# Expert gate-table build: how the high and low weight products are combined for the odd batches, on the tensor and vector engines

A Trainium2 kernel in raw Bass, reviewed for correctness before it was run.

## The reference

~~~python
import jax
import jax.numpy as jnp
from jax import lax
import numpy as np
D_MODEL = 1024
BATCH = 1
SEQ = 256
DEPTH = 2
HGRN_HEADS = 4
HGRN_DIM = 128
HGRN_WIDTH = HGRN_HEADS * HGRN_DIM
RET_HEADS = 4
RET_DIM = 128
RET_WIDTH = RET_HEADS * RET_DIM
SWA_Q_HEADS = 8
SWA_KV_HEADS = 2
SWA_DIM = 64
SWA_Q_WIDTH = SWA_Q_HEADS * SWA_DIM
SWA_KV_WIDTH = SWA_KV_HEADS * SWA_DIM
WINDOW = 128
SWA_BLOCK = 128
N_BRANCHES = 3
CHUNK = 64
ROPE_THETA = 10000.0
N_MEM = 256
X_HEADS = 4
X_DIM = D_MODEL // X_HEADS
PEER_HEADS = 8
PEER_N_KEYS = 128
PEER_N_EXPERTS = PEER_N_KEYS * PEER_N_KEYS
PEER_TOPK = 16
PEER_QDIM = 256
PEER_HALF = PEER_QDIM // 2
PEER_TOK_BLOCK = 128
EPS = 1e-6
NEG_BIG = -1e30
TINY = 1e-30
IN_SIZES = (HGRN_WIDTH,) * 4 + (RET_WIDTH,) * 4 + (SWA_Q_WIDTH, SWA_KV_WIDTH, SWA_KV_WIDTH, N_BRANCHES * D_MODEL)
IN_COLS = int(sum(IN_SIZES))
IN_SPLITS = tuple(int(c) for c in np.cumsum(IN_SIZES)[:-1])
kernel_name = 'hybrid_hgrn2_retnet_swa_peer'
def rmsnorm(x, g):
    xf = x.astype(jnp.float32)
    y = xf * lax.rsqrt(jnp.mean(xf * xf, axis=-1, keepdims=True) + EPS)
    if g is not None:
        y = y * g.astype(jnp.float32)
    return y.astype(x.dtype)
def rope(a, pos, inv_freq):
    ang = pos.astype(jnp.float32)[:, :, None, None] * inv_freq
    cos, sin = jnp.cos(ang), jnp.sin(ang)
    a1, a2 = jnp.split(a.astype(jnp.float32), 2, axis=-1)
    return jnp.concatenate([a1 * cos - a2 * sin, a2 * cos + a1 * sin], axis=-1).astype(a.dtype)
def split_heads(a, n):
    return a.reshape(a.shape[0], a.shape[1], n, -1)
def bhtd(a):
    return jnp.swapaxes(a, 1, 2)
def to_chunks(a):
    b, h, t, d = a.shape
    return jnp.moveaxis(a.reshape(b, h, t // CHUNK, CHUNK, d), 2, 0)
def from_chunks(a):
    n, b, h, c, d = a.shape
    return jnp.moveaxis(a, 0, 2).reshape(b, h, n * c, d)
def hgrn2_chunkwise(q, k, v, log_f):
    f32 = jnp.float32
    b, h, t, dk = q.shape
    dv = v.shape[-1]
    causal = jnp.tril(jnp.ones((CHUNK, CHUNK), dtype=bool))[:, :, None]
    def step(state, inp):
        qc, kc, vc, gc = inp
        cum = jnp.cumsum(gc, axis=2)
        o_inter = jnp.einsum('bhtk,bhkv->bhtv', qc * jnp.exp(cum), state)
        rel = jnp.where(causal, cum[:, :, :, None, :] - cum[:, :, None, :, :], NEG_BIG)
        scores = jnp.einsum('bhtk,bhsk,bhtsk->bhts', qc, kc, jnp.exp(rel))
        o = o_inter + jnp.einsum('bhts,bhsv->bhtv', scores, vc)
        last = cum[:, :, -1:, :]
        state = jnp.exp(last[:, :, 0, :, None]) * state + jnp.einsum('bhsk,bhsv->bhkv', kc * jnp.exp(last - cum), vc)
        return state, o
    s0 = jnp.zeros((b, h, dk, dv), f32)
    xs = tuple(to_chunks(a.astype(f32)) for a in (q, k, v, log_f))
    _, o = lax.scan(step, s0, xs)
    return from_chunks(o).astype(q.dtype)
def retention_chunkwise(q, k, v, log_gamma):
    f32 = jnp.float32
    b, h, t, dk = q.shape
    dv = v.shape[-1]
    idx = jnp.arange(CHUNK, dtype=f32)
    rel = idx[:, None] - idx[None, :]
    decay = jnp.exp(jnp.where(rel >= 0, log_gamma[:, None, None] * rel, NEG_BIG))
    q_decay = jnp.exp(log_gamma[:, None] * (idx + 1.0))[:, :, None]
    k_decay = jnp.exp(log_gamma[:, None] * (CHUNK - 1.0 - idx))[:, :, None]
    c_decay = jnp.exp(log_gamma * CHUNK)[:, None, None]
    def step(state, inp):
        qc, kc, vc = inp
        o_inter = jnp.einsum('bhtk,bhkv->bhtv', qc, state) * q_decay
        scores = jnp.einsum('bhtk,bhsk->bhts', qc, kc) * decay
        o = o_inter + jnp.einsum('bhts,bhsv->bhtv', scores, vc)
        state = c_decay * state + jnp.einsum('bhsk,bhsv->bhkv', kc * k_decay, vc)
        return state, o
    s0 = jnp.zeros((b, h, dk, dv), f32)
    xs = tuple(to_chunks(a.astype(f32)) for a in (q, k, v))
    _, o = lax.scan(step, s0, xs)
    return from_chunks(o).astype(q.dtype)
def swa_sink_attention(q, k, v, sinks):
    f32 = jnp.float32
    b, hq, t, dh = q.shape
    hkv = k.shape[1]
    g = hq // hkv
    nb = t // SWA_BLOCK
    qb = q.reshape(b, hkv, g, nb, SWA_BLOCK, dh)
    def band(a):
        ab = a.reshape(b, hkv, nb, SWA_BLOCK, dh)
        prev = jnp.pad(ab, ((0, 0), (0, 0), (1, 0), (0, 0), (0, 0)))[:, :, :-1]
        return jnp.concatenate([prev, ab], axis=3)
    kw, vw = band(k), band(v)
    s = jnp.einsum('bhgnqd,bhnkd->bhgnqk', qb, kw).astype(f32) * (dh ** -0.5)
    qi = jnp.arange(SWA_BLOCK)[:, None] + SWA_BLOCK
    ki = jnp.arange(2 * SWA_BLOCK)[None, :]
    rel = qi - ki
    in_window = (rel >= 0) & (rel < WINDOW)
    has_prev = (jnp.arange(nb) > 0)[:, None, None] | (ki >= SWA_BLOCK)[None]
    s = jnp.where(in_window[None] & has_prev, s, NEG_BIG)
    sink = sinks.astype(f32).reshape(1, hkv, g, 1, 1, 1)
    m = jnp.maximum(jnp.max(s, axis=-1, keepdims=True), sink)
    p = jnp.exp(s - m)
    denom = jnp.sum(p, axis=-1, keepdims=True) + jnp.exp(sink - m)
    o = jnp.einsum('bhgnqk,bhnkd->bhgnqd', p / denom, vw.astype(f32))
    return o.reshape(b, hq, t, dh).astype(q.dtype)
def memory_cross_attention(h, m, wq, wk, wv, wo):
    b, t, d = h.shape
    nm = m.shape[1]
    q = (h @ wq).reshape(b, t, X_HEADS, X_DIM)
    k = (m @ wk).reshape(b, nm, X_HEADS, X_DIM)
    v = (m @ wv).reshape(b, nm, X_HEADS, X_DIM)
    s = jnp.einsum('bthd,bmhd->bhtm', q, k).astype(jnp.float32) * (X_DIM ** -0.5)
    p = jax.nn.softmax(s, axis=-1)
    o = jnp.einsum('bhtm,bmhd->bthd', p, v.astype(jnp.float32)).reshape(b, t, d).astype(h.dtype)
    return o @ wo
def peer_ffn(h, wq, sub_keys, u_tab, v_tab):
    f32 = jnp.float32
    b, t, d = h.shape
    q = (h @ wq).reshape(b, t, PEER_HEADS, 2, PEER_HALF)
    s = jnp.einsum('bthpd,phnd->bthpn', q, sub_keys).astype(f32)
    sv, si = lax.top_k(s, PEER_TOPK)
    cand = (sv[..., 0, :, None] + sv[..., 1, None, :]).reshape(b, t, PEER_HEADS, PEER_TOPK * PEER_TOPK)
    cv, ci = lax.top_k(cand, PEER_TOPK)
    e1 = jnp.take_along_axis(si[..., 0, :], ci // PEER_TOPK, axis=-1)
    e2 = jnp.take_along_axis(si[..., 1, :], ci % PEER_TOPK, axis=-1)
    n_blk = (b * t) // PEER_TOK_BLOCK
    n_sel = PEER_HEADS * PEER_TOPK
    idx = (e1 * PEER_N_KEYS + e2).reshape(n_blk, PEER_TOK_BLOCK, n_sel)
    gate = jax.nn.softmax(cv, axis=-1).reshape(n_blk, PEER_TOK_BLOCK, n_sel)
    hb = h.reshape(n_blk, PEER_TOK_BLOCK, d)
    def block(args):
        hh, ii, gg = args
        act = jax.nn.gelu(jnp.einsum('td,ted->te', hh, u_tab[ii]).astype(f32), approximate=False)
        return jnp.einsum('te,ted->td', gg * act, v_tab[ii].astype(f32)).astype(hh.dtype)
    return lax.map(block, (hb, idx, gate)).reshape(b, t, d)
def setup_inputs(seed: int = 0) -> dict:
    key = jax.random.key(seed)
    ks = jax.random.split(key, 24)
    f32 = jnp.float32
    nrm = lambda k, shape, scale: jax.random.normal(k, shape, f32) * scale
    gain = lambda k, shape: 1.0 + 0.02 * jax.random.normal(k, shape, f32)
    offset = jax.random.randint(ks[2], (BATCH, 1), 0, 4096, dtype=jnp.int32)
    positions = offset + jnp.arange(SEQ, dtype=jnp.int32)[None, :]
    return {
        'x': nrm(ks[0], (BATCH, SEQ, D_MODEL), 1.0),
        'mem': nrm(ks[1], (BATCH, N_MEM, D_MODEL), 1.0),
        'positions': positions,
        'ln_mix': gain(ks[3], (DEPTH, D_MODEL)),
        'w_in': nrm(ks[4], (DEPTH, D_MODEL, IN_COLS), D_MODEL ** -0.5),
        'lb_param': nrm(ks[5], (DEPTH, HGRN_WIDTH), 1.0),
        'hgrn_norm': gain(ks[6], (DEPTH, HGRN_WIDTH)),
        'swa_sinks': nrm(ks[7], (DEPTH, SWA_Q_HEADS), 0.5),
        'w_br_hgrn': nrm(ks[8], (DEPTH, HGRN_WIDTH, D_MODEL), HGRN_WIDTH ** -0.5),
        'w_br_ret': nrm(ks[9], (DEPTH, RET_WIDTH, D_MODEL), RET_WIDTH ** -0.5),
        'w_br_swa': nrm(ks[10], (DEPTH, SWA_Q_WIDTH, D_MODEL), SWA_Q_WIDTH ** -0.5),
        'w_out': nrm(ks[11], (DEPTH, D_MODEL, D_MODEL), D_MODEL ** -0.5),
        'ln_xq': gain(ks[12], (DEPTH, D_MODEL)),
        'ln_xkv': gain(ks[13], (DEPTH, D_MODEL)),
        'w_xq': nrm(ks[14], (DEPTH, D_MODEL, D_MODEL), D_MODEL ** -0.5),
        'w_xk': nrm(ks[15], (DEPTH, D_MODEL, D_MODEL), D_MODEL ** -0.5),
        'w_xv': nrm(ks[16], (DEPTH, D_MODEL, D_MODEL), D_MODEL ** -0.5),
        'w_xo': nrm(ks[17], (DEPTH, D_MODEL, D_MODEL), D_MODEL ** -0.5),
        'ln_ffn': gain(ks[18], (DEPTH, D_MODEL)),
        'peer_wq': nrm(ks[19], (DEPTH, D_MODEL, PEER_HEADS * PEER_QDIM), D_MODEL ** -0.5),
        'peer_keys': nrm(ks[20], (DEPTH, 2, PEER_HEADS, PEER_N_KEYS, PEER_HALF), PEER_HALF ** -0.5),
        'peer_u': nrm(ks[21], (DEPTH, PEER_N_EXPERTS, D_MODEL), D_MODEL ** -0.5),
        'peer_v': nrm(ks[22], (DEPTH, PEER_N_EXPERTS, D_MODEL), PEER_HEADS ** -0.5),
        'ln_final': gain(ks[23], (D_MODEL,)),
    }
def reference(x, mem, positions, ln_mix, w_in, lb_param, hgrn_norm, swa_sinks, w_br_hgrn, w_br_ret, w_br_swa, w_out, ln_xq, ln_xkv, w_xq, w_xk, w_xv, w_xo, ln_ffn, peer_wq, peer_keys, peer_u, peer_v, ln_final):
    f32 = jnp.float32
    b, t, d = x.shape
    swa_inv_freq = ROPE_THETA ** (-jnp.arange(0, SWA_DIM, 2, dtype=f32) / SWA_DIM)
    ret_inv_freq = ROPE_THETA ** (-jnp.linspace(0.0, 1.0, RET_DIM // 2, dtype=f32))
    log_gamma = jnp.log(1.0 - 2.0 ** (-5.0 - jnp.arange(RET_HEADS, dtype=f32)))
    lb_sm = jax.nn.softmax(lb_param.astype(f32), axis=0)
    lower = jnp.cumsum(lb_sm, axis=0) - lb_sm[0]
    for l in range(DEPTH):
        h = rmsnorm(x, ln_mix[l])
        (hq, hf, hi, hg, rq, rk, rv, rg, sq, sk, sv, gate_logits) = jnp.split(h @ w_in[l], IN_SPLITS, axis=-1)
        lb = lower[l]
        z = hf.astype(f32)
        f_gate = lb + (1.0 - lb) * jax.nn.sigmoid(z)
        log_f = jnp.log(jnp.maximum(f_gate, TINY))
        k_in = (1.0 - lb) * jax.nn.sigmoid(-z)
        qa = bhtd(split_heads(jax.nn.silu(hq), HGRN_HEADS)) * (HGRN_DIM ** -0.5)
        oa = hgrn2_chunkwise(qa, bhtd(split_heads(k_in, HGRN_HEADS)), bhtd(split_heads(hi, HGRN_HEADS)), bhtd(split_heads(log_f, HGRN_HEADS)))
        oa = rmsnorm(bhtd(oa).reshape(b, t, HGRN_WIDTH), hgrn_norm[l]) * jax.nn.silu(hg)
        y_a = oa @ w_br_hgrn[l]
        qb = bhtd(rope(split_heads(rq, RET_HEADS), positions, ret_inv_freq))
        kb = bhtd(rope(split_heads(rk, RET_HEADS), positions, ret_inv_freq)) * (RET_DIM ** -0.5)
        ob = retention_chunkwise(qb, kb, bhtd(split_heads(rv, RET_HEADS)), log_gamma)
        ob = rmsnorm(bhtd(ob), None).reshape(b, t, RET_WIDTH) * jax.nn.silu(rg)
        y_b = ob @ w_br_ret[l]
        qc = bhtd(rope(split_heads(sq, SWA_Q_HEADS), positions, swa_inv_freq))
        kc = bhtd(rope(split_heads(sk, SWA_KV_HEADS), positions, swa_inv_freq))
        oc = swa_sink_attention(qc, kc, bhtd(split_heads(sv, SWA_KV_HEADS)), swa_sinks[l])
        y_c = bhtd(oc).reshape(b, t, SWA_Q_WIDTH) @ w_br_swa[l]
        gates = jax.nn.sigmoid(gate_logits.reshape(b, t, N_BRANCHES, d))
        mixed = gates[:, :, 0] * y_a + gates[:, :, 1] * y_b + gates[:, :, 2] * y_c
        x = x + mixed @ w_out[l]
        x = x + memory_cross_attention(rmsnorm(x, ln_xq[l]), rmsnorm(mem, ln_xkv[l]), w_xq[l], w_xk[l], w_xv[l], w_xo[l])
        x = x + peer_ffn(rmsnorm(x, ln_ffn[l]), peer_wq[l], peer_keys[l], peer_u[l], peer_v[l])
    return rmsnorm(x, ln_final)
_drawn_inputs = setup_inputs
def setup_inputs(seed=0):
    import zlib
    import numpy as np
    out = dict(_drawn_inputs(seed))
    spreads = {}
    factors = {'swa_sinks': 4.165, 'ln_xq': 3.651, 'ln_xkv': 3.042, 'ln_final': 2.904}
    for name, (base, spread) in spreads.items():
        noise = np.random.default_rng([zlib.crc32(name.encode()), seed]).standard_normal(out[name].shape)
        drawn = base * np.exp(spread * noise) if base else spread * noise
        out[name] = jnp.asarray(drawn.astype(out[name].dtype))
    for name, factor in factors.items():
        out[name] = (out[name] * factor).astype(out[name].dtype)
    return out
~~~

## The kernel before

This version passed the check below.

Parts that the change does not touch are left out, as marked.

~~~python
from contextlib import ExitStack
import numpy as np
import concourse.bass as bass
from concourse import mybir
ALU = mybir.AluOpType
ACT = mybir.ActivationFunctionType
AX = mybir.AxisListType
F32 = mybir.dt.float32
F32R = mybir.dt.float32r
BF16 = mybir.dt.bfloat16
I32 = mybir.dt.int32
U32 = mybir.dt.uint32
P = 128
D = 1024
KC = D // P
T = 256
NT = T // P
DEPTH = 2
EPS = 1e-6
TINY = 1e-30
NEG_BIG = -1e30
HEADS = 4
SWA_DIM = 64
N_MEM = 256
XH = 4
PH = 8
TOPK = 16
NK = 128
SLOTS = 4
AHEAD = 96
BATCH = 4
CHUNK = 16
CHUNKS = T // CHUNK
BATCHES = T // BATCH
GB = 8
PURE = 9
MIXED = 2
ALONE = PURE * SLOTS + 2
WOVEN = 28
TURN = 2 * AHEAD - NK
G_RQ, G_RK, G_RV, G_RG, G_SQ, G_SKV, G_HF, G_HQ, G_HI, G_HG = range(10)
G_GATE = 10
G_BR0, G_LATE, G_BR1, G_BR2 = 15, 16, 17, 18
G_BR = (G_BR0, G_BR1, G_BR2)
G_OUT, G_XK, G_XQ, G_XV, G_XO = 19, 21, 23, 25, 27
G_WQ = 29
G_AHEAD = 33
G_MAIN = G_AHEAD + AHEAD // SLOTS
N_MAIN = (NK - AHEAD) // 2
G_TAIL = G_MAIN + N_MAIN
N_TAIL = AHEAD // SLOTS
GROUPS = G_TAIL + N_TAIL
T_RQ, T_RV, T_RG, T_SQ, T_SKV, T_HF, T_HQ, T_HI, T_HG, T_GATE = 0, 8, 12, 16, 20, 24, 28, 32, 36, 40
T_LATE = 64
T_BR = (60, 68, 72)
T_OUT, T_XK, T_XQ, T_XV, T_XO, T_WQ, TILES = 76, 84, 92, 100, 108, 116, 132
P_RV, P_SV, P_HI, P_XV, PAIRS = 0, 2, 3, 5, 9
SQUARES = KC + KC + KC // 2
GATES_OF = (0, KC, 2 * KC)
LEVELS = (0, 1, 2, 4, 8, 16, 32, 64, 128)
def lay_constants():
# ... lines 62 to 66 left out
    freq = np.stack([np.tile(ret, 2), np.tile(swa, 4)], 1)
# ... lines 68 to 94 left out
def build(nc, a):
    ctx = ExitStack()
    with ctx:
        def sb(name, shape, dt=F32):
            return ctx.enter_context(nc.sbuf_tensor(name, shape, dt))
        sems = {}
        def sem(name):
            if name not in sems:
                sems[name] = ctx.enter_context(nc.semaphore(name))
# ... lines 104 to 109 left out
        with nc.sbuf_tensor("o_r", [P, 6144], F32R) as o_r:
# ... lines 111 to 135 left out
        with nc.sbuf_tensor("arena_r", [P, 27392], F32R) as arena_r:
# ... lines 137 to 225 left out
        bank = ctx.enter_context(nc.psum_tensor("banks", [P, 8, 512], F32))
# ... lines 227 to 239 left out
        def tile_out(n):
            return bank[:, 4 + n % 2, 0:T]
        def table_out(parity):
            return pview(6 - 4 * parity, 2, "p (t u b) -> p t u b", t=BATCH, u=2)
        def batches_of(q):
# ... lines 245 to 256 left out
        def _(sp):
# ... lines 258 to 274 left out
            for l in range(DEPTH):
                def gate_tile(j, parity):
                    sp.wait_ge(sem("multiplied"), l * NK + j * GB - GB)
                    sp.dma_start(gate_tiles[:, parity], a["gates"][:, :, bass.ds(j * GB, GB), :].rearrange("c p b t -> p c b t")
                                 ).then_inc(sem(f"gate{parity}_loaded"), 16)
                def refills(g, slots=range(SLOTS)):
                    for s in slots:
# ... lines 282 to 284 left out
                for parity in range(2):
                    sp.wait_ge(sem(f"gates_kept{parity}"), l * 128 + 144)
                sp.dma_start(gate_tiles[:, 0], a["gates"][:, :, 0:GB, :].rearrange("c p b t -> p c b t")
                             ).then_inc(sem("gate0_loaded"), 16)
# ... lines 289 to 318 left out
        N_CONST = 4 * 16
# ... lines 320 to 330 left out
        def _(pe):
# ... lines 332 to 354 left out
            def folded_sum(n):
                pe.wait_ge(sem("tiles_folded"), n + 1)
                pe.matmul(bank[:, 6, 0:T], ones[:, :], square[:, 0, :], start=True, stop=True).then_inc(sem("summed"), 1)
            for l in range(DEPTH):
                def ev(name, n=1, per=1):
                    pe.wait_ge(sem(name), l * per + n)
                def settle():
                    pe.sem_inc(sem("pe_settled"), 1)
                def wait_tile(g, s):
                    pe.wait_ge(sem(f"low{s}"), l * GROUPS + g + 1)
# ... lines 365 to 368 left out
                def product3(out, lhs, rhs, first, last):
                    pe.matmul(out, lhs[0], rhs[0], start=first, stop=False)
                    pe.matmul(out, lhs[0], rhs[1], start=False, stop=False)
                    return pe.matmul(out, lhs[1], rhs[0], start=False, stop=last)
                def weights(s, k):
                    return [w[:, s, k * P:(k + 1) * P] for w in (w_hi, w_lo)]
                def feature_tile(g, s, n, src, norm=None, pairs=None, parts=None):
                    wait_tile(g, s)
# ... lines 377 to 386 left out
                def token_pair(g, s, n, src):
                    wait_tile(g, s)
                    wait_tile(g, s + 1)
                    for t in range(NT):
                        bank_free(n + t)
                        for k in range(KC):
                            m = product3(tile_out(t).rearrange("p (a n) -> p a n", a=2),
                                         [v[:, k, t * P:(t + 1) * P] for v in src],
                                         [w[:, s:s + 2, k * P:(k + 1) * P] for w in (w_hi, w_lo)], k == 0, k == KC - 1)
                        m.then_inc(sem("token_half") if t == 0 else sem(f"slot{s}_used"), 1)
                def token_group(g, n, src):
                    for s in (0, 2):
# ... lines 399 to 407 left out
                for t in range(2 * SLOTS):
                    feature_tile(G_RQ + t // SLOTS, t % SLOTS, T_RQ + t, u_r, parts=None if t else "u_ready")
                    if t == 0:
                        folded_pairs(l)
# ... lines 412 to 415 left out
                for n, src in enumerate((rq, rk)):
                    for j in range(2):
                        m = pe.matmul(bank[:, 2 * n + j, :], rot[:, 0, :], src[:, 2 * j:2 * j + 2, :],
                                      start=True, stop=True)
                    m.then_inc(sem("ret_rotated"), 1)
                token_group(G_RV, T_RV, hr)
                group(G_RG, T_RG, feature_tile, hr)
                ev("ret_roped")
                for hd in range(HEADS):
                    pe.matmul(bank[:, hd, 0:2 * P], rk[:, hd, 0:P], rq[:, hd, :], start=True, stop=True)
                    m = pe.matmul(bank[:, hd, 2 * P:3 * P], rk[:, hd, P:T], rq[:, hd, P:T], start=True, stop=True)
                m.then_inc(sem("ret_scored"), 1)
                group(G_SQ, T_SQ, feature_tile, hr)
                token_pair(G_SKV, 0, T_SKV, hr)
                feature_tile(G_SKV, 2, T_SKV + 2, hr)
                wait_tile(G_SKV, 3)
                pe.sem_inc(sem("slot3_used"), 1)
                def weighted(values, out0):
                    for hd in range(HEADS):
                        o = pview(out0, 2, "p (h t) -> p h t", h=HEADS)[:, hd, :]
                        v = values[:, :, hd * P:(hd + 1) * P]
                        pe.matmul(o[:, 0:P], v[:, 0, :], st[:, hd, 0:P], start=True, stop=True)
                        pe.matmul(o[:, P:T], v[:, 0, :], st[:, hd, P:2 * P], start=True, stop=False)
                        m = pe.matmul(o[:, P:T], v[:, 1, :], st[:, hd, 2 * P:3 * P], start=False, stop=True)
                    return m
                ev("ret_decayed")
                weighted(rv, 6).then_inc(sem("ret_summed"), 1)
                all_free(T_HF)
                for j in range(2):
                    pe.matmul(bank[:, j, :], rot[:, 1, :], wqk[:, 2 * j:2 * j + 2, :], start=True, stop=True)
                pe.matmul(bank[:, 2, 0:T], rot[:, 1, :], wqk[:, 4, :], start=True, stop=True
                          ).then_inc(sem("win_rotated"), 1)
                group(G_HF, T_HF, feature_tile, hr)
                ev("win_roped")
                ev("ret_squared")
                for j in range(2):
                    m = pe.matmul(bank[:, j, :], ones[:, :], rtmp[:, 2 * j:2 * j + 2, :], start=True, stop=True)
                m.then_inc(sem("ret_normsum"), 1)
                group(G_HQ, T_HQ, feature_tile, hr)
                def window_scores(half):
                    p0 = half * SWA_DIM
                    for j in range(4):
                        q = wqk[p0:p0 + SWA_DIM, j, :]
                        k = wqk[p0:p0 + SWA_DIM, 4, :]
                        pe.matmul(bank[:, j, 0:P], q[:, 0:P], k[:, 0:P], start=True, stop=True)
                        m = pe.matmul(bank[:, j, P:3 * P], q[:, P:T], k, start=True, stop=True)
                    m.then_inc(sem("win_scored"), 1)
                def window_turn(half):
# ... lines 464 to 468 left out
                def window_values(half):
# ... lines 470 to 472 left out
                    for j in range(4):
                        v = wv[:, :, p0:p0 + SWA_DIM]
                        pe.matmul(o[p0:p0 + SWA_DIM, j, 0:P], v[:, 0, :], wpt[:, j, 0:P], start=True, stop=True)
                        pe.matmul(o[p0:p0 + SWA_DIM, j, P:T], v[:, 0, :], wpt[:, j, P:2 * P], start=True, stop=False)
                        m = pe.matmul(o[p0:p0 + SWA_DIM, j, P:T], v[:, 1, :], wpt[:, j, 2 * P:3 * P],
                                      start=False, stop=True)
                    m.then_inc(sem("win_summed"), 1)
                ev("ret_rooted")
# ... lines 481 to 498 left out
                def level(i, left=left, right=right):
                    ev("level_ready", i + 1, 9)
                    for j in range(HEADS * NT):
                        m = pe.matmul(pview(0, 2, "p (j t) -> p j t", j=8)[:, j, :], left[:, j * P:(j + 1) * P],
                                      right[:, j * P:(j + 1) * P], start=True, stop=True)
                    m.then_inc(sem("level_scored"), 1)
                def level_across():
                    ev("level_ready", 9, 9)
                    for hd in range(HEADS):
                        m = pe.matmul(bank[:, 2, hd * P:(hd + 1) * P], left[:, hd * T:hd * T + P],
                                      right[:, hd * T + P:(hd + 1) * T], start=True, stop=True)
                    m.then_inc(sem("level_scored"), 1)
                level(0, kin, qin)
                for q in range(12):
                    feature_tile(G_GATE + 2 + q // SLOTS, q % SLOTS, T_GATE + 8 + q, hr)
                    if q % 3:
                        i = q // 3 * 2 + q % 3
                        if i < 8:
                            level(i)
                        else:
                            level_across()
                def branch_group(b):
# ... lines 521 to 541 left out
                with pe.Fori(0, 2) as i:
                    for s in range(SLOTS):
                        feature_tile(G_OUT + i, s, T_OUT + i * SLOTS + s, hr, pairs=None if s else "mixed_low")
                all_free(T_XK)
                ev("mn_low", KC, KC)
# ... lines 547 to 581 left out
                with pe.Fori(0, 2) as i:
                    for s in range(SLOTS):
                        feature_tile(G_XO + i, s, T_XO + i * SLOTS + s, xo_r, pairs=None if s else "xo_low")
                def key_scores(i, r):
                    pe.wait_ge(sem("bank_free"), l * TILES + T_WQ + (i * 2 + r + 1) * SLOTS + 2)
                    pe.wait_ge(sem("keys_out"), l * 4 + i * 2 + r + 1)
                    for t in range(NT):
                        for k in range(SLOTS):
                            m = pe.matmul(bank[:, 2 * r + t, k * P:(k + 1) * P],
                                          pq[:, r * SLOTS + k, t * P:(t + 1) * P],
                                          keys[:, bass.ds((i * 2 + r) * SLOTS + k, 1), :].rearrange("p a n -> p (a n)"),
                                          start=True, stop=True)
                    m.then_inc(sem("keys_scored"), 1)
                ev("keys_loaded", 16, 16)
                settle()
                for i in range(2):
                    for r in range(2):
                        for k in range(SLOTS):
                            first = (i, r) == (0, 0)
                            feature_tile(G_WQ + i * 2 + r, k, T_WQ + (i * 2 + r) * SLOTS + k, v_r if first else hr,
                                         norm=2 if (i, r, k) == (0, 1, 0) else None, parts="v_ready" if first and k == 0 else None)
                            if first and k == 0:
                                folded_sum(l * 2 + 1)
                            if (r, k) == (1, 1):
                                key_scores(i, 0)
                    key_scores(i, 1)
                def up(g, s, b, parity):
                    wait_tile(g, s)
                    pe.wait_ge(sem("up_free"), l * NK + b + 1)
                    for k in range(KC):
                        m = product3(tile_out(parity), weights(s, k), [v[:, k, :] for v in hr], k == 0, k == KC - 1)
                    m.then_inc(sem(f"slot{s}_used"), 1)
                def up_group(i):
                    for s in range(SLOTS):
                        up(G_AHEAD + i, s, i * SLOTS + s, s)
                settle()
                with pe.Fori(0, PURE) as i:
                    up_group(i)
                def selection_turn(t):
                    ev("selected", t + 1, NT)
                    for n in range(3):
                        m = pe.transpose(bank[:, t, n * P:(n + 1) * P], sel[:, t, n, :], ident[:, :])
                    m.then_inc(sem("sel_turned"), 1)
                ev("keys_out", 6, 4)
                for t in range(NT):
                    up(G_AHEAD + PURE, t, PURE * SLOTS + t, t)
                for t in range(NT):
                    selection_turn(t)
                def spread(j, parity):
                    pe.wait_ge(sem("hot_ready"), l * BATCHES + j + 1)
                    pe.wait_ge(sem("spread_free"), l * BATCHES + j + 1)
                    for t in range(BATCH):
                        m = pe.matmul(table_out(parity)[:, t, :, :], one1[:, parity, t, :], one2[:, parity, t, :, :],
                                      start=True, stop=True)
                    m.then_inc(sem("spread"), 1)
                settle()
                for i in range(MIXED):
                    for q in range(WOVEN):
                        for j in batches_of(q):
                            spread(i * (BATCHES // MIXED) + j, j % 2)
                        up(G_AHEAD + PURE + (q + 2) // SLOTS + i * (WOVEN // SLOTS), (q + 2) % SLOTS,
                           ALONE + q + i * WOVEN, q)
                for q in range(ALONE + MIXED * WOVEN, AHEAD):
                    up(G_AHEAD + q // SLOTS, q % SLOTS, q, q)
                ev("sel_turned_out", 2, 2)
                ev("spread_free", BATCHES + 2, BATCHES)
                for b in range(4):
                    pe.matmul(bank[:, b, :], zeros[:, :], bc(zeros[:, :], 1, 4), start=True, stop=True)
                def down(g, s, n, parity):
                    wait_tile(g, s)
                    pe.wait_ge(sem("gated"), l * NK + n + 1)
                    for t in range(NT):
                        for u, v in ((0, 0), (1, 0), (0, 1)):
                            for half in range(2):
                                m = pe.matmul(bank[:, 2 * t + half, :], gated_r[v][:, parity, t * P:(t + 1) * P],
                                              (w_hi, w_lo)[u][:, s, half * 512:(half + 1) * 512],
                                              start=False, stop=True, skip_group_check=True)
                        m.then_inc(sem(f"slot{s}_used") if t else sem("down_half"), 1)
                settle()
                with pe.Fori(0, N_MAIN) as i:
                    for r in range(2):
                        up(G_MAIN + i, 2 * r, AHEAD + i * 2 + r, r)
                        down(G_MAIN + i, 2 * r + 1, i * 2 + r, r)
                settle()
                with pe.Fori(0, N_TAIL) as i:
                    for s in range(SLOTS):
                        down(G_TAIL + i, s, NK - AHEAD + i * SLOTS + s, s % 2)
                pe.wait_ge(sem("up_free"), l * NK + NK + 2)
                for t in range(NT):
                    for k in range(KC):
                        if k % 4 == 0:
                            ev(f"y_out{t}{k // 4}")
                        m = pe.transpose(bank[:, 4 + k // 2, (k % 2) * T + t * P:(k % 2) * T + (t + 1) * P],
                                         y_rows[:, t, k * P:(k + 1) * P], ident[:, :])
                        if t and k % 2:
                            m.then_inc(sem("y_turned"), 1)
            rms_pairs(DEPTH * SQUARES, 0)
        @block.scalar
        def _(act):
            def high_part(g, s):
                loaded(act, g, s)
                act.activation(w_hi[:, s, :], ring[:, s, :], ACT.Copy).then_inc(sem(f"high{s}"), 1)
            act.sem_inc(sem("bank_free"), 2)
            act.sem_inc(sem("up_free"), 2)
            act.sem_inc(sem("keys_out"), 2)
            act.sem_inc(sem("keys_read"), 2)
            act.sem_inc(sem("spread_free"), 2)
            for parity in range(2):
                act.sem_inc(sem(f"gates_kept{parity}"), 16)
            act.wait_ge(sem("lb_shifted"), 1)
            act.activation(lbp, lower_all[:, :, :], ACT.Exp).then_inc(sem("lb_exp"), 1)
# ... lines 693 to 713 left out
            for l in range(DEPTH):
# ... lines 715 to 752 left out
                def by_feature(dst):
                    return lambda n: dst[:, bass.ds(n, 1), :]
                def evac_pair(g, s, pair, dst, cols=2 * P):
                    ev("token_half", pair + 1, PAIRS)
                    act.activation(dst(0), tile_out(0)[:, 0:cols], ACT.Copy).then_inc(sem("bank_free"), 1)
                    used(act, l * GROUPS + g, s)
                    act.activation(dst(1), tile_out(1)[:, 0:cols], ACT.Copy).then_inc(sem("bank_free"), 1)
                    act.sem_inc(sem(f"slot{s + 1}_used"), 1)
                    high_part(l * GROUPS + g + 1, s)
                    high_part(l * GROUPS + g + 1, s + 1)
# ... lines 763 to 780 left out
                copied(T_SKV + 3)
                act.sem_inc(sem("bank_free"), 1)
                ev("ret_summed")
                ro = pview(6, 2, "p (h t) -> p h t", h=HEADS)
# ... lines 785 to 849 left out
                for q in range(12):
                    if q % 3 != 1:
                        level_exp(q // 3 * 2 + (2 if q % 3 else 1))
                    gate_out(8 + q)
                copied(T_BR[0])
# ... lines 855 to 858 left out
                def gates_on(g0, n):
                    return act.activation(gates[:, g0:g0 + n, :], gates[:, g0:g0 + n, :], ACT.Sigmoid)
                gates_on(GATES_OF[0], KC).then_inc(sem("gates_ready"), 1)
                scores_across()
# ... lines 863 to 887 left out
                def square_of(k, n):
                    act.wait_ge(sem("bank_free"), l * TILES + n + k + 3)
                    act.activation(square[:, k, :] if k else fold, x[:, k, :], ACT.Square).then_inc(sem("squared"), 1)
                for k in range(KC):
                    if k < SLOTS:
# ... lines 893 to 936 left out
                for i in range(2):
# ... lines 938 to 948 left out
                    scores_out(1)
                def gelu(g, s, parity, slot):
                    used(act, l * GROUPS + g, s)
                    act.activation(actv[:, slot, :] if isinstance(slot, int) else
                                   actv[:, bass.ds(slot, 1), :].rearrange("p a t -> p (a t)"),
                                   tile_out(parity), ACT.Gelu).then_inc(sem("up_free"), 1)
                    high_part(l * GROUPS + g + 1, s)
                def gelu_group(i):
# ... lines 957 to 970 left out
                ev("keys_read", 6, 4)
                def spread_out(j, parity, chunk, at):
                    act.wait_ge(sem("spread"), l * BATCHES + j + 3)
                    act.activation(chunk[:, :, at:at + BATCH], table_out(parity).rearrange("p t u b -> p u b t")[:, 0], ACT.Copy
                                   ).then_inc(sem("table_high"), 1)
                per_chunk = CHUNK // BATCH
                def keep_chunk(i, c):
                    act.wait_ge(sem("spread_free"), l * BATCHES + i * (BATCHES // MIXED) + (c + 1) * per_chunk + 2)
                    act.dma_start(a["gates"][bass.ds(i * (CHUNKS // MIXED) + c, 1)].rearrange("c p b t -> (c p) b t"),
                                  stage[:, c % 2]).then_inc(sem(f"gates_kept{c % 2}"), 16)
# ... lines 981 to 994 left out
                for q in range(ALONE + MIXED * WOVEN, AHEAD):
                    gelu(G_AHEAD + q // SLOTS, q % SLOTS, q, q)
                def gated_high(m, parity):
                    act.wait_ge(sem("multiplied"), l * NK + m + 1)
                    act.activation(gated_r[0][:, parity, :], product, ACT.Copy
# ... lines 1000 to 1039 left out
        def _(dve):
# ... lines 1041 to 1106 left out
            for l in range(DEPTH):
# ... lines 1108 to 1180 left out
                def rope(dst, rotated, tmp, n, tiles):
                    link(dve.tensor_tensor(tmp, rotated, bc(sinb[:, n, :], 1, tiles), ALU.mult))
                    link(dve.tensor_tensor(dst, dst, bc(cosb[:, n, :], 1, tiles), ALU.mult))
                    return dve.tensor_tensor(dst, dst, tmp, ALU.add)
                out_of_banks(T_RV)
                ev("trig", 2, 2)
# ... lines 1187 to 1240 left out
                dve.scalar_tensor_tensor(cum, small_f, 1.0, cum, ALU.max, ALU.mult).then_inc(sem("forget"), 1)
                dve.sem_inc(sem("level_ready"), 1)
                def log_sums():
                    ev("log_forget")
# ... lines 1245 to 1248 left out
                def halves(v, m):
                    return v.rearrange("p (b s m) -> p b s m", s=2, m=m)
                def span_of(m):
                    c = halves(cum, m)
                    dve.tensor_tensor(halves(span, m)[:, :, 0, :], bc(c[:, :, 0, m - 1], 2, m), c[:, :, 0, :],
                                      ALU.subtract).then_inc(sem("span_ready"), 1)
                def take_level(i):
                    ev("level_scored", i + 1, 9)
                    if i == 0:
                        return dve.tensor_tensor(st2, scored, bc(bc(ident[:, :], 1, 2), 1, HEADS), ALU.mult)
                    settle()
                    return dve.copy_predicated(st2, bc(bc(level_mask[:, i - 1, :], 1, 2), 1, HEADS), scored)
                def first_span():
                    window_low(0)
# ... lines 1263 to 1270 left out
                for i, m in enumerate(LEVELS):
# ... lines 1272 to 1278 left out
                    link(dve.tensor_tensor(halves(right, m)[:, :, 1, :], halves(qin, m)[:, :, 1, :],
                                           halves(span, m)[:, :, 1, :], ALU.mult))
                    dve.sem_inc(sem("level_ready"), 1)
                    if i < 8:
                        c = halves(cum, m)
                        link(dve.tensor_tensor(c[:, :, 1, :], c[:, :, 1, :], bc(c[:, :, 0, m - 1], 2, m), ALU.add))
                        span_of(2 * m)
                dve.sem_inc(sem("hgrn_scores"), 1)
                def low_mixed(s):
                    low_of(hr[1][:, 2 * s:2 * s + 2, :], mixed_end[s], hr[0][:, 2 * s:2 * s + 2, :],
                           "mixed_high", s + 1, SLOTS, "mixed_low")
                def gate_branch(b, tiles=range(SLOTS)):
                    g0 = GATES_OF[b]
                    ev("gates_ready", b + 1, 3)
                    for s in tiles:
# ... lines 1294 to 1297 left out
                        if b == 0:
                            dve.tensor_tensor(o, y, g, ALU.mult).then_inc(sem("bank_free"), 1)
                        else:
                            dve.tensor_tensor(g, y, g, ALU.mult).then_inc(sem("bank_free"), 1)
                            out_of_banks(T_BR[b] + s + 1)
                            if b == 2:
                                dve.wait_ge(sem("mixed_ready"), l * 2 * SLOTS + s + 1)
                            dve.tensor_tensor(mixed_end[s], mixed_end[s] if b == 2 else o, g, ALU.add).then_inc(sem("mixed_ready"), 1)
                            if b == 2 and s:
                                low_mixed(s - 1)
# ... lines 1308 to 1329 left out
                def fold_tile(n, k):
                    dve.wait_ge(sem("squared"), l * SQUARES + KC // 2 + n * KC + k + 1)
                    if k > 1:
                        dve.wait_ge(sem("tile_added"), (l * 2 + n) * (KC - 2) + k - 1)
                    dve.tensor_tensor(fold if k < KC - 1 else square[:, 0, :], fold, square[:, k, :], ALU.add
                                      ).then_inc(sem("tile_added" if k < KC - 1 else "tiles_folded"), 1)
                for k in range(KC):
                    if k < SLOTS:
# ... lines 1338 to 1389 left out
                def top16(rows, read=None):
# ... lines 1391 to 1401 left out
                    if read:
                        dve.sem_inc(sem(read), 1)
                    settle()
                    every(lambda vals, ids, data, work: dve.max(out=vals[:, 8:16], in_=work))
                    settle()
                    every(lambda vals, ids, data, work: dve.max_index(ids[:, 8:16], vals[:, 8:16], work))
                for q in range(4):
                    ev("keys_out", q + 3, 4)
                    top16([(best[:, t, 2 * q + k // 2, k % 2, :], idx[:, t, 2 * q + k // 2, k % 2, :],
                            kscore[:, q % 2, t, k, :], work[:, t, k, :]) for t in range(NT) for k in range(SLOTS)],
                          "keys_read")
                for t in range(NT):
                    link(dve.tensor_copy(idxb[:, t], idx[:, t]))
                    link(dve.tensor_tensor(cand.rearrange("p h (i j) -> p h i j", i=TOPK),
                                           bc(best[:, t, :, 0, :], 3, TOPK), bc(best[:, t, :, 1, :], 2, TOPK), ALU.add))
                    top16([(cbest[:, t, hd], cidx[:, hd], cand[:, hd], candw[:, hd]) for hd in range(PH)])
                    link(dve.tensor_copy(gsum[:, t], cbest[:, t, :, 0]))
                    dve.tensor_tensor(cbest[:, t], cbest[:, t], bc(gsum[:, t], 2, TOPK), ALU.subtract
                                      ).then_inc(sem("cand_max"), 1)
                    cflat = cidx.rearrange("p h k -> p (h k)")
                    dve.tensor_single_scalar(cij[:, 0, :], cflat, 4, ALU.logical_shift_right)
                    link(dve.tensor_single_scalar(cij[:, 1, :], cflat, 15, ALU.bitwise_and))
                    link(dve.tensor_copy(cijb, cij))
                    for side in range(2):
                        link(dve.tensor_tensor(hot, bc(cijb[:, side, :], 2, TOPK), bc(iota[:, 0:TOPK], 1, P), ALU.is_equal))
                        hot4 = hot.rearrange("p (h k) i -> p h k i", h=PH)
                        link(dve.tensor_tensor(hot4, hot4, bc(idxb[:, t, :, side, :], 2, TOPK), ALU.mult))
                        link(dve.tensor_reduce(sel[:, t, side, :], hot, AX.X, ALU.add))
                        if t == NT - 1:
                            if side == 0:
                                ev("cand_exp")
                                link(dve.tensor_reduce(gsum, cbest, AX.X, ALU.add))
                                link(dve.reciprocal(gsum, gsum))
                            dve.tensor_tensor(sel[:, side, 2, :].rearrange("p (h k) -> p h k", h=PH), cbest[:, side],
                                              bc(gsum[:, side], 2, TOPK), ALU.mult).then_inc(sem("selected"), 1)
                def one_hots(i, j, parity):
                    dve.wait_ge(sem("spread"), l * BATCHES + i * (BATCHES // MIXED) + j + 1)
                    dve.tensor_tensor(one1[:, parity], bc(iota_f[:, :], 1, BATCH),
                                      bc(bank[:, bass.ds(i, 1), j * BATCH:(j + 1) * BATCH].rearrange("p a t -> p (a t)"), 2, P),
                                      ALU.is_equal)
                    for t in range(BATCH):
                        at = bass.ds(i * P + j * BATCH + t, 1)
                        ins = dve.scalar_tensor_tensor(one2[:, parity, t], bc(iota_f[:, :], 1, 2), col2[:, at],
                                                       bank[:, bass.ds(i, 1), :].rearrange(
                                                           "p a (u v t) -> p (a u) v t", u=2, v=2)[
                                                           :, :, 1, j * BATCH + t:j * BATCH + t + 1].to_broadcast([P, 2, P]), ALU.is_equal, ALU.mult)
                    ins.then_inc(sem("hot_ready"), 1)
                per_chunk = CHUNK // BATCH
                def spread_out(i, j, parity):
                    dve.wait_ge(sem("table_high"), l * BATCHES + i * (BATCHES // MIXED) + j + 1)
                    table = table_out(parity).rearrange("p t u b -> p u b t")
                    at = j % per_chunk * BATCH
                    chunk = stage[:, j // per_chunk % 2, :, at:at + BATCH]
                    dve.tensor_tensor(chunk, chunk, table[:, 1], ALU.add).then_inc(sem("spread_free"), 1)
                def low_part(g, s):
                    dve.wait_ge(sem(f"high{s}"), l * GROUPS + g + 1)
                    dve.tensor_tensor(w_lo[:, s, :], ring[:, s, :], w_hi[:, s, :], ALU.subtract
                                      ).then_inc(sem(f"low{s}"), 1)
                settle()
                for i in range(MIXED):
                    dve.wait_ge(sem("sel_turned_out"), l * NT + i + 1)
                    at = bass.ds(i * P, P)
                    w_first, w_whole, w_rest = [bank[:, bass.ds(i, 1), n * P:(n + 1) * P].rearrange("p a t -> p (a t)")
                                                for n in (1, 2, 3)]
                    dve.tensor_tensor(w_rest, w_whole, w_head_r[:, at], ALU.subtract)
                    dve.tensor_copy(w_first, w_head_r[:, at]).then_inc(sem("weights_split"), 1)
                    dve.wait_ge(sem("weights_split"), l * MIXED + i + 1)
                    for q in range(WOVEN):
                        for j in batches_of(q):
                            one_hots(i, j, j % 2)
                            if j > 1:
                                spread_out(i, j - 2, j % 2)
                    for j in range(BATCHES // MIXED - 2, BATCHES // MIXED):
                        spread_out(i, j, j % 2)
                def multiply(m, slot, parity, b):
                    a3 = actv[:, slot, :] if isinstance(slot, int) else \
                        actv[:, bass.ds(slot, 1), :].rearrange("p a t -> p (a t)")
                    if not (isinstance(m, int) and m == 0):
                        dve.wait_ge(sem("gated"), l * NK + m)
                    dve.tensor_tensor(product.rearrange("p (c t) -> p c t", c=CHUNKS),
                                      a3.rearrange("p (c t) -> p c t", c=CHUNKS), gate_tiles[:, parity, :, b, :], ALU.mult
                                      ).then_inc(sem("multiplied"), 1)
                def gated_low(m, parity):
                    dve.wait_ge(sem("gated_high"), l * NK + m + 1)
                    dve.tensor_tensor(gated_r[1][:, parity, :], product, gated_r[0][:, parity, :],
                                      ALU.subtract).then_inc(sem("gated"), 1)
                settle()
                low_part(G_MAIN, 0)
                low_part(G_MAIN, 1)
                dve.wait_ge(sem("up_free"), l * NK + AHEAD + 2)
                ev("gate0_loaded", 16, 128)
                multiply(0, TURN, 0, 0)
                gated_low(0, 0)
                def main(i, last):
                    for r in range(16):
                        n, g = i * 16 + r, G_MAIN + i * 8 + r // 2
                        used(dve, l * GROUPS + g - 1 + r % 2, 3 - 2 * (r % 2))
                        if r % 8 == 7:
                            dve.wait_ge(sem(f"gate{1 - r // 8}_loaded"), l * 128 + i * 16 + 16 * (1 + r // 8))
                        multiply(n + 1, 0 if last and r == 15 else TURN + n + 1, (r + 1) // 8 % 2, (r + 1) % 8)
                        low_part(g + r % 2, 2 - 2 * (r % 2))
                        gated_low(n + 1, (r + 1) % 2)
                        low_part(g + r % 2, 3 - 2 * (r % 2))
                with dve.Fori(0, N_MAIN // 8 - 1) as i:
                    main(i, False)
                main(N_MAIN // 8 - 1, True)
                settle()
                low_part(G_TAIL, 2)
# ... lines 1510 to 1524 left out
                with dve.Fori(0, N_TAIL // 4 - 1) as i:
                    tail(i, False)
                tail(N_TAIL // 4 - 1, True)
                if l + 1 < DEPTH:
                    link(dve.tensor_copy(small[:, :], smalls[:, l + 1, :]))
# ... lines 1530 to 1549 left out
def kernel(x, mem, positions, ln_mix, w_in, lb_param, hgrn_norm, swa_sinks, w_br_hgrn, w_br_ret, w_br_swa, w_out,
# ... lines 1551 to 1554 left out
    def by_chunk(v):
        v = np.asarray(v)
        return np.ascontiguousarray(v.reshape(v.shape[:-1] + (-1, P)).swapaxes(-1, -2))
    def tiles(w):
        rows, cols = w.shape
        return w.reshape(rows // P, P, cols // P, P).transpose(2, 1, 0, 3).reshape(cols // P, P, -1)
    stream = np.empty((DEPTH * GROUPS * SLOTS, P, D), f)
    keys = np.empty((DEPTH, P, 2 * PH, NK), f)
# ... lines 1563 to 1603 left out
    aps = {n: nc.dram_tensor(f"in_{n}", v.shape, mybir.dt.from_np(v.dtype), kind="ExternalInput").ap()
           for n, v in arrays.items()}
    aps["gates"] = nc.dram_tensor("gates_dram", (CHUNKS, P, NK, CHUNK), F32, kind="Internal").ap()
    aps["out"] = nc.dram_tensor("out_dram", (P, KC, T), F32, kind="ExternalOutput").ap()
    build(nc, aps)
    r = run_bass_kernel_spmd(nc, [{f"in_{n}": v for n, v in arrays.items()}], core_ids=[0])
    y = r.results[0]["out_dram"]
    return np.ascontiguousarray(y.transpose(2, 1, 0)).reshape(1, T, D)
~~~

## The change

Each batch of four tokens multiplies one-hot matrices to spread the selected gate weights over the expert grid. The weight is carried as a high and a low part in two column blocks: ScalarE copies the high one and VectorE then adds the low one. For odd batches the change has TensorE add the two parts itself, as a two-matmul accumulation group in PSUM. ScalarE's copy then already holds the full gate, and VectorE only passes on the release of the banks. Even batches keep the old path, so the work is shared between the engines.

~~~diff
--- before.py
+++ after.py
@@ -630,10 +630,15 @@
                 def spread(j, parity):
                     pe.wait_ge(sem("hot_ready"), l * BATCHES + j + 1)
                     pe.wait_ge(sem("spread_free"), l * BATCHES + j + 1)
                     for t in range(BATCH):
-                        m = pe.matmul(table_out(parity)[:, t, :, :], one1[:, parity, t, :], one2[:, parity, t, :, :],
-                                      start=True, stop=True)
+                        if parity:
+                            for u in range(2):
+                                m = pe.matmul(table_out(parity)[:, t, 0, :], one1[:, parity, t, :], one2[:, parity, t, u, :],
+                                              start=(u == 0), stop=(u == 1))
+                        else:
+                            m = pe.matmul(table_out(parity)[:, t, :, :], one1[:, parity, t, :], one2[:, parity, t, :, :],
+                                          start=True, stop=True)
                     m.then_inc(sem("spread"), 1)
                 settle()
                 for i in range(MIXED):
                     for q in range(WOVEN):
@@ -1448,8 +1453,11 @@
                     ins.then_inc(sem("hot_ready"), 1)
                 per_chunk = CHUNK // BATCH
                 def spread_out(i, j, parity):
                     dve.wait_ge(sem("table_high"), l * BATCHES + i * (BATCHES // MIXED) + j + 1)
+                    if parity:
+                        dve.sem_inc(sem("spread_free"), 1)
+                        return
                     table = table_out(parity).rearrange("p t u b -> p u b t")
                     at = j % per_chunk * BATCH
                     chunk = stage[:, j // per_chunk % 2, :, at:at + BATCH]
                     dve.tensor_tensor(chunk, chunk, table[:, 1], ALU.add).then_inc(sem("spread_free"), 1)
~~~

## The check

The check is the build for the chip, then a run in the instruction-level simulator with its race detector on. The run must end, and the outputs must be finite and agree with the reference within bounds. The ways it can end:

A. it passes
B. a data race: two accesses to the same memory (SBUF, PSUM or DRAM) that nothing orders, a PSUM bank conflict among them
C. a semaphore race: a wait that different increments can meet, or an increment or clear that is not ordered with a wait and can change what the wait sees
D. deadlock or hang: instructions wait on each other for ever, whether the build finds the cycle, the simulator stops, or the run times out
E. NaN or inf turns up in an output or on the way
F. wrong values: finite, but they differ from the reference by more than the check allows
G. a read of memory that was never written or still holds another tile's data, or an access out of bounds
H. the build refuses the kernel: no space, an operand or instruction that the hardware rules do not allow, or a check of the builder such as low-precision accumulation
I. the chip stops the program with an error

## The review, before the run

**PSUM accumulation.** `table_out(1)` is banks 2 and 3. Each token takes 256 fp32 columns, so two tokens share a bank. For each `t`, `start=(u == 0)` clears the bank's written bits and overwrites 128 columns, and `u == 1` adds to those same columns. The next token's start clears bits in the same bank, but the previous token's group has already stopped. The PSUM page of the Trainium skill says that start clears bits and not data, so finished sums survive. No two groups are open at once. Safe.

**Unwritten columns.** `table_out(1)[:, t, 1, :]` is no longer written by `spread`. Its only visible reader was `table[:, 1]` in the DVE `spread_out`, which now returns first. The ACT copy takes `[:, 0]`. Before `down`, the zero matmuls with `start=True` rewrite banks 0 to 3 whole. Safe.

**Values.** `one2` holds the one-hot times `w_first` (u=0) and times `w_rest` (u=1), both against the same `one1`. High plus low in fp32 PSUM replaces a DVE fp32 add of the same two products. Operand dtypes are unchanged, and the shapes agree at 128 by 128. Safe.

**Operand reuse.** `spread` is still incremented by the last matmul, now t=3, u=1. `one_hots(j)` therefore overwrites `one1`/`one2[parity]` only after both parts of batch j-2 are done.

**Counts.** Every `spread_out` still adds one to `spread_free`: 32 per `i`, 64 per layer, plus the initial 2. `spread(j)` waits for j+1, `keep_chunk` for (c+1)*4+2, and the end of the phase for `BATCHES + 2`. All are reachable, so there is no deadlock. Parity is a Python integer on both engines.

**Odd data path.** ACT reads the bank and writes the stage columns, then increments `table_high`. DVE waits for it and increments `spread_free`. PE may then rewrite banks 2 and 3, and `keep_chunk` may start its DMA. The chain is complete for the odd batch itself.

**Least trusted place: `dve.sem_inc(sem("spread_free"), 1)`.** `spread_free` now has two kinds of increment, one on a completing `tensor_tensor` and one standalone. Take j=0 and 1. `spread(2)` waits for 3, meaning 2 plus the increment of batch 0's add. Batch 1's increment needs only `table_high` at 2, which follows `spread(1)`. `spread(1)` needed only the initial 2, so neither semaphore proves that batch 0's add has finished.

If `sem_inc` could overtake DVE work in flight, it could satisfy that wait while batch 0's add still reads banks 6 and 7. The same holds at every odd j up to 29. The PSUM page warns of exactly this for an increment on a trailing nop and recommends a drain.

The passing code suggests that this `sem_inc` does wait for earlier engine work:

- PE's `settle` is nothing but `pe.sem_inc(sem("pe_settled"), 1)`, which would settle nothing otherwise.
- In `top16`, `dve.sem_inc(sem(read), 1)` releases `kscore` to ACT and stands before the `settle()`. The instructions ahead of it must read `data`. `kscore[:, q % 2]` is reused two rounds later, so an overtaking increment would already have been a race.

Against that, `copied(T_SKV + 3)` and `link(...)` precede other `sem_inc` calls, as if order had to be supplied. Those waits may serve other hazards, and their definitions are not shown. If the increment drains, batch 0's add precedes batch 1's increment, all the batches' increments come from one engine in order, and `keep_chunk` also sees the even adds finished.

**Bank conflicts.** PE on banks 2/3 or 6/7, `up` on 4/5 and `one_hots` on 0/1 are as before.

Chances: A 66%, B 8%, C 17%, D 2%, E 1%, F 2%, G 1%, H 2%, I 1%.

Forecast: A

## The result

The version failed with a semaphore race.

~~~text
SemaphoreRace: DVE (I-16512) increments semaphore 185:spread_free from 3 to 4 and is not ordered after PE (I-4609)'s wait for it >= 3, which can be met by DVE (I-16504) (incremented it to 3) and also by this update: on hardware the wait may pass after either.
~~~

## The repair

A later version passed the same check. Against the failing version:

~~~diff
--- before.py
+++ after.py
@@ -1449,19 +1449,19 @@
                         ins = dve.scalar_tensor_tensor(one2[:, parity, t], bc(iota_f[:, :], 1, 2), col2[:, at],
                                                        bank[:, bass.ds(i, 1), :].rearrange(
                                                            "p a (u v t) -> p (a u) v t", u=2, v=2)[
                                                            :, :, 1, j * BATCH + t:j * BATCH + t + 1].to_broadcast([P, 2, P]), ALU.is_equal, ALU.mult)
                     ins.then_inc(sem("hot_ready"), 1)
                 per_chunk = CHUNK // BATCH
                 def spread_out(i, j, parity):
                     dve.wait_ge(sem("table_high"), l * BATCHES + i * (BATCHES // MIXED) + j + 1)
                     if parity:
-                        dve.sem_inc(sem("spread_free"), 1)
+                        dve.tensor_copy(mx[:, 0:1], bank[:, 0, 0:1]).then_inc(sem("spread_free"), 1)
                         return
                     table = table_out(parity).rearrange("p t u b -> p u b t")
                     at = j % per_chunk * BATCH
                     chunk = stage[:, j // per_chunk % 2, :, at:at + BATCH]
                     dve.tensor_tensor(chunk, chunk, table[:, 1], ALU.add).then_inc(sem("spread_free"), 1)
                 def low_part(g, s):
                     dve.wait_ge(sem(f"high{s}"), l * GROUPS + g + 1)
                     dve.tensor_tensor(w_lo[:, s, :], ring[:, s, :], w_hi[:, s, :], ALU.subtract
                                       ).then_inc(sem(f"low{s}"), 1)
~~~

## Why

The fault is in the new branch of DVE's `spread_out`: `dve.sem_inc(sem("spread_free"), 1)` followed by `return`. For odd batches it replaces an increment attached to an engine instruction, `dve.tensor_tensor(...).then_inc(sem("spread_free"), 1)`, with a standalone one. Even batches keep the attached form, so one semaphore now has two kinds of increment from one engine.

**The message in numbers.** ScalarE adds 2 to `spread_free` at the start. In the first layer, `spread(j)` waits for `l * BATCHES + j + 1`, so the wait for 3 is `spread(2)`. Batch 0's add takes the count from 2 to 3, and batch 1's release takes it from 3 to 4.

The instruction numbers agree. In DVE order, the add of batch 0 (I-16504) is followed by `one_hots` for batch 3: one wait, one `tensor_tensor` and four `scalar_tensor_tensor`. Then come the `table_high` wait of batch 1 and its `sem_inc`. That is the eighth instruction after the add, I-16512, if each call gives one instruction.

**Why either can meet the wait.** Batch 1's `sem_inc` waits only for `table_high` at 2. That needs ScalarE's copy of batch 1, which needs `spread(1)`. `spread(1)` needs `spread_free` at 2, which ScalarE supplied. Nothing on this path needs batch 0's add to have completed, and nothing needs PE to have passed its wait for 3.

If the standalone increment lands while the add is in flight, it makes the 3. `spread(2)` may then write banks 6 and 7 while the add still reads `table[:, 1]` from them.

**What the three versions show.** In all three, batch 1's increment is equally unordered with PE's wait. It was attached to an add in the passing version before, and it is attached to a copy in the repair. Both passed. Only the standalone form failed.

So what changed is the order between the two increments. When both are attached to DVE instructions, batch 1's cannot come before batch 0's, and a count of 3 proves that the add is done. A standalone increment is not held behind the add in the checker's ordering.

**The repair.** Its one changed line is `dve.tensor_copy(mx[:, 0:1], bank[:, 0, 0:1]).then_inc(sem("spread_free"), 1)`. The copied value serves no visible purpose; the copy is a carrier. Its increment comes when the copy completes, behind the earlier add in the same engine's order. This cures the fault and does not merely quiet the check, because a count of 3 again implies that banks 6 and 7 have been read.

Reading bank 0 is ordered too. While `i` is 0, `one_hots` already reads that bank, and PE's zero matmuls, its next visible writer, wait for `BATCHES + 2`, which includes the last copy.

The two-matmul accumulation in `spread` and the skipping of the add are not wrong in themselves. The repair keeps both.

**Not settled.** The checker's exact rule for `sem_inc` is not printed. The definitions of `link`, of DVE's `settle` and of `copied` are left out, so it is open why other standalone increments in the kernel pass. A wait for the preceding add's completion before the `sem_inc` should also serve (not run).

## On a chip

It could do harm on a chip: the Trainium skill's "PSUM — Partial Sum Buffer" page classes semaphore operations as sequencer-only, and says that the sequencer waits for earlier instructions to be dispatched, not completed. The standalone increment could then let PE write banks 6 and 7 while VectorE's add reads them, which that page describes as a collision error with wrong data. Whether the timing would occur in practice is not shown.

## The review in hindsight

The review found the right line, the right wait (`spread(2)` for 3) and the right pair of increments, and described the failure the tool reported. It then chose A with C at 17%.

The step that went wrong is "The passing code suggests that this `sem_inc` does wait for earlier engine work". That was inferred from two analogies.

The first was PE's `settle`, where only a `sem_inc` on `pe_settled` is shown. Its name was taken as a sign that it drains, though no visible line waits on that semaphore. The second was `dve.sem_inc(sem(read), 1)` in `top16`, where lines just before it are left out and could supply the order. Every increment of `keys_read` in view is also standalone, so it is not the mixed case.

The nearer precedent was in view. `bank_free` mixes attached increments with `act.sem_inc(sem("bank_free"), 1)`, and there `copied(T_SKV + 3)` stands directly before the standalone one. The review mentioned the `copied` call, though not that `bank_free` is mixed, and set it aside with "Those waits may serve other hazards".

It had also cited the rule that an increment on a trailing nop does not signal completion. The visible `spread_out` supplied no completion wait for the preceding add, so by that rule the suspicion was still open.

Its checks of the accumulation, the columns, the values and the counts stand, since the repaired version keeps the same matmuls and the same number of increments, and passed.

## What to carry to other kernels

When a change skips an engine instruction but keeps its semaphore increment as a standalone one, check what orders that increment after earlier instructions on the same engine. If other increments of the semaphore are attached to instructions, ask whether a waiter's count can be reached by the standalone one first. Totals that add up do not answer this: all counts here were right. Attaching the increment to a small engine instruction restored the order in the run above.
